# A change to a kernel

A Trainium2 kernel in raw Bass. Each change is traced through the code before it is run; then its result is given, and at the end why.

## The inputs

From the reference program:

~~~python
D_MODEL = 1024
BATCH = 1
SEQ = 256
DEPTH = 2
N_A_LAYERS = DEPTH // 2
N_B_LAYERS = DEPTH - N_A_LAYERS
GLA_HEADS = 4
GLA_KEY_DIM = D_MODEL // 2
GLA_VAL_DIM = D_MODEL
GLA_HK = GLA_KEY_DIM // GLA_HEADS
GLA_HV = GLA_VAL_DIM // GLA_HEADS
GLA_GATE_RANK = 16
GLA_GATE_NORM = 16.0
GLA_CHUNK = 64
A_PROJ = 2 * GLA_KEY_DIM + 2 * GLA_VAL_DIM + GLA_GATE_RANK
SWA_HEAD_DIM = 64
SWA_Q_HEADS = D_MODEL // SWA_HEAD_DIM
SWA_GROUP = 8
SWA_KV_HEADS = SWA_Q_HEADS // SWA_GROUP
WINDOW = 128
BLOCK = 128
KV_PROJ = 2 * SWA_KV_HEADS * SWA_HEAD_DIM
REL_BUCKETS = 32
REL_MAX_DIST = 128
D_FF = 4 * D_MODEL
EPS = 1e-6
NEG = -1e30
DEPTH_2 = 1
GRID_W = 64
HEAD_DIM_A = 128
N_Q_HEADS_A = 8
N_KV_HEADS_A = 2
ROPE_THETA = 10000.0
Q_BLOCK = 128
HEAD_DIM_B = 64
N_HEADS_PER_DIL = 4
DIL_PAIRS = ((128, 1), (512, 4), (2048, 16))
N_HEADS_B = N_HEADS_PER_DIL * len(DIL_PAIRS)
BAND_BLOCK = 64
N_REL_BUCKETS = 32
REL_MAX_DIST_2 = 1024
D_FF_2 = 4 * D_MODEL
D_PLE = 256
NORM_EPS = 1e-6
def setup_inputs(seed=0):
    out = dict(first_inputs(seed))
    for name, value in second_inputs(seed + 1).items():
        if name != "x":
            out[name + "_2"] = value
    return out
def setup_inputs(seed=0):
    import zlib
    import numpy as np
    out = dict(_drawn_inputs(seed))
    spreads = {}
    factors = {'a_onorm': 5.153,
     'kv_norm': 8.0,
     'b_sinks': 6.324,
     'ln_mlp': 3.58,
     'ln_final': 2.669,
     'norm_mix_g_2': 4.493,
     'b_gate_2': 8.0,
     'q_norm_g_2': 8.0,
     'k_norm_g_2': 8.0,
     'norm_ple_g_2': 62.84,
     'norm_mlp_g_2': 3.688}
    for name, (base, spread) in spreads.items():
        noise = np.random.default_rng([zlib.crc32(name.encode()), seed]).standard_normal(out[name].shape)
        drawn = base * np.exp(spread * noise) if base else spread * noise
        out[name] = __import__('jax').numpy.asarray(drawn.astype(out[name].dtype))
    for name, factor in factors.items():
        out[name] = (out[name] * factor).astype(out[name].dtype)
    return out
~~~

## The kernel

This version passes the check below. Parts that the changes do not touch are left out, as marked.

~~~python
from contextlib import ExitStack
import concourse.bass as bass
from concourse import mybir
import numpy as np
ALU = mybir.AluOpType
ACT = mybir.ActivationFunctionType
F32 = mybir.dt.float32
F32R = mybir.dt.float32r
I32 = mybir.dt.int32
AX = mybir.AxisListType.X
T, D, FF = 256, 1024, 4096
EPS = 1e-6
# ... lines 13 to 15 left out
    def then_inc(self, *a):
        return self
# ... lines 18 to 22 left out
class Marks:
# ... lines 24 to 29 left out
        self.n, self.used, self.held, self.met, self.before = {}, {}, {}, {}, {}
# ... lines 31 to 34 left out
    def up(self, name, key=0, step=1):
        self.n[name] = self.n.get(name, 0) + step
        self.value[name, key] = (name, self.n[name])
        return self.sem(name), step
    def up_dma(self, name, key=0):
        return self.up("d_" + name, key, 16)
    def at(self, name, key=0):
        if not self.counted:
            return self.value.get((name, key), (name, 0))
        return self.value[name, key]
    def dma(self, name, key=0):
        return self.at("d_" + name, key)
    def due(self, who, *events):
        for name, v in events:
            if v and self.met.get((who, name), 0) < v:
                self.met[who, name] = v
                yield self.sem(name), v
    def take(self, tile, *ns):
        if not self.counted:
            self.before[tile] = [self.held[n] for n in ns if n in self.held]
            self.used[ns[0]] = self.used.get(ns[0], 0) + 1
            self.tile[tile] = ns[0], self.used[ns[0]], self.before[tile]
            for n in ns:
                self.held[n] = tile
        return self.banks[:, ns[0], :]
    def bank(self, tile):
        return self.banks[:, self.tile[tile][0] if tile in self.tile else 0, :]
# ... lines 62 to 70 left out
    def filled(self, tile):
        return self.sem("ps%d_full" % self.tile[tile][0]), 1
    def emptied(self, tile):
        return self.sem("ps%d_read" % (self.tile[tile][0] if tile in self.tile else 0)), 1
    def full(self, tile):
        b, n, _ = self.tile.get(tile, (0, 0, 0))
        return "ps%d_full" % b, n
    def empty(self, tile):
        b, n, _ = self.tile.get(tile, (0, 0, 0))
        return "ps%d_read" % b, n
def run_all(*gens):
    gens = [(g, n) for g, n in gens]
    while gens:
        for it in list(gens):
# ... lines 85 to 94 left out
class Views:
    def __init__(self, S, A):
        self.S, self.A = S, A
        M, RR, xs = S["M"], S["RR"], S["xs"]
        self.M, self.x, self.xs, self.G, self.RB, self.st = M, S["x"], xs, S["G"], S["RB"], S["st"]
# ... lines 100 to 132 left out
        self.KTA = M[:, 12288:12800]
        self.SA = self.QA[:, :, 0:1024]
        self.SB = M[:, 4608:6656].rearrange("p (c n) -> p c n", c=2)
        self.BG, self.BG2 = M[:, 12800:13824], M[:, 6656:7680]
        self.PT = M[:, 0:512].rearrange("p (c n) -> p c n", c=2)
        self.PW = M[:, 4096:6144].rearrange("p (c n) -> p c n", c=2)
        self.SG = M[:, 6144:8192].rearrange("p (c n) -> p c n", c=2)
    def up_r(self, n):
        return self.M[:, 1024 + 512 * (n % 4):1536 + 512 * (n % 4)]
    def u_part(self, n, part):
        i, o = (n // 2) % 2, (n % 2) * 2
        return self.uT[i][part][:, o:o + 2, :].rearrange("p k t -> p (k t)")
    def two(self, part, k2):
        return part[:, k2:k2 + 2, :].rearrange("p k t -> p (k t)")
    def sw_s(self, p):
        return self.M[:, 2816 + 768 * (p % 3):3584 + 768 * (p % 3)].rearrange("p (h k) -> p h k", h=2)
    def sw_v(self, p):
        return self.M[:, 5120 + 768 * (p % 2):5888 + 768 * (p % 2)].rearrange("p (h k) -> p h k", h=2)
    def di_s(self, c):
        return self.M[:, 4608 + c * 1536:6144 + c * 1536]
    def di_p(self, j):
        return self.M[:, 7680 + 768 * j:8448 + 768 * j]
    def di_c(self, i):
        return self.S["cc"][:, 8 * i:8 * i + 8]
    def fu_c(self, h):
        return self.S["cc"][:, 32 + 8 * (h % 3):40 + 8 * (h % 3)]
    def q_scale(self, h, sign):
        a = (56 if sign > 0 else 72) + h
        return self.S["cc"][:, a:a + 9:8]
    def fu_s(self, h):
        return self.M[:, 512 * (h % 3):512 * (h % 3) + 512]
    def fu_p(self, h):
        return self.M[:, 1536 + 512 * (h % 2):2048 + 512 * (h % 2)]
# ... lines 166 to 171 stand in the diff
    if s in (1, 5):
        return K.empty(("pa" if s == 1 else "po", 512 * n, c))
    if s == 3:
        return K.empty(("pr", n, c))
    return K.empty(("dn", {2: 0, 4: 1, 6: 2}[s], n, c))
def all_x(K, s):
    return [x_ready(K, s, c, n) for c in range(2) for n in range(2)]
def gains_ready(K, s):
    return K.at("g_both") if s == 4 else K.empty(("g", 0 if s == 0 else 1))
def tensor_program(pe, K, V):
    A, x, ident = V.A, V.x, V.ident
    hT, yT, uT, oB = V.hT, V.yT, V.uT, V.oB
    turn = {"misc": 0, "acc": 0, "block": 0}
    count = {"qk": 0}
    def misc():
        turn["misc"] += 1
        return 4 + (turn["misc"] - 1) % 4
    def misc_pair():
        turn["misc"] += turn["misc"] % 2
        return misc(), misc()
    def acc_pair():
        turn["acc"] += 1
        n = (turn["acc"] - 1) % 2
        return [2 * n, 2 * n + 1]
    def due(*events):
        return K.due("pe", *events)
    def take(tile, *banks):
        b = K.take(tile, *banks)
        for w in due(*K.vacant(tile)):
            pe.wait_ge(*w)
        return b
    def mm(out, lhsT, rhs, start, stop):
        return pe.matmul(out, lhsT, rhs, start=start, stop=stop, skip_group_check=True)
# ... lines 205 to 207 left out
    def prod(out, sh, sl, mh, ml, first, last):
        mm(out, sh, mh, first, False)
        mm(out, sh, ml, False, False)
        return mm(out, sl, mh, False, last)
# ... lines 212 to 214 left out
    def stand_high(out, j, hi, cols, xT, ks, ready, first):
        for k in ks:
            await_(K.at("w_hi", (0, k // 2) if j == 0 and k < 4 else j), ready(k))
            mm(out, hi[:, k, cols], xT[0][:, k, :], first and k == ks[0], False)
            mm(out, hi[:, k, cols], xT[1][:, k, :], False, False)
    def stand_low(out, j, lo, cols, xT, ks, last):
        for k in ks:
            await_(K.at("w_lo", (0, k // 2) if j == 0 and k < 4 else j))
            t = mm(out, lo[:, k, cols], xT[0][:, k, :], False, last and k == ks[-1])
# ... lines 224 to 229 left out
    def weights_move(out, j, hi, lo, cols, xT, tok, ks, k0, ready, first, last):
        for k in ks:
            await_(K.at("w_hi", j), ready(k))
            mm(out, xT[0][k][:, tok], hi[:, k - k0, cols], first and k == ks[0], False)
            mm(out, xT[1][k][:, tok], hi[:, k - k0, cols], False, False)
        for k in ks:
            await_(K.at("w_lo", j))
            t = mm(out, xT[0][k][:, tok], lo[:, k - k0, cols], False, last and k == ks[-1])
        return t
    def block(src, kt, n):
        j = turn["block"]
        turn["block"] += 1
        if not K.counted:
            K.blocks.append((src, kt, n))
# ... lines 244 to 246 left out
    def gemm_a(name, w, c0, n, xT, ready, hook=None, after=None):
        kt = xT[0].shape[1]
        for f in range(0, n, 256):
# ... lines 250 to 252 left out
            b = take(tile, misc())
# ... lines 254 to 271 left out
            t.then_inc(*K.filled(tile))
# ... lines 273 to 276 left out
    def gemm_up(name, w, c0, n, ready, hook=None):
        def part(b, i, j, hi, lo, ks):
            for k in ks:
                await_(K.at("w_hi", j), ready(k))
                mm(b[:, i, :], hi[:, k, 128 * i:128 * i + 128], V.hT2[:, k, :], k == 0, False)
            await_(K.at("w_lo", j))
            for k in ks:
                t = mm(b[:, i, T:2 * T], lo[:, k, 128 * i:128 * i + 128], hT[0][:, k, :], False, k == 7)
            return t
        blocks = []
        for f in range(0, n, 256):
# ... lines 288 to 291 left out
            blocks.append((tile, b, j, hi, lo))
# ... lines 293 to 298 left out
            if not hook:
                t.then_inc(*K.filled(tile))
                K.value["w_used", j] = K.full(tile)
                yield
        for tile, b, j, hi, lo in blocks if hook else []:
            for i in range(2):
                t = part(b, i, j, hi, lo, range(4, 8))
            t.then_inc(*K.filled(tile))
            K.value["w_used", j] = K.full(tile)
            yield
    def gemm_b(name, w, c0, n, xT, ready, pairs=None, short=()):
        xT = xT if isinstance(xT[0], list) else [k_tiles(part) for part in xT]
        kt = len(xT[0])
        for f in range(0, n, 512):
            m = min(512, n - f)
            per = min(kt, SLOT // m)
            bs = acc_pair() if pairs is None else [2 * pairs, 2 * pairs + 1]
            bank = {}
            for k0 in range(0, kt, per):
                j, hi, lo = block(w[k0 * 128:(k0 + per) * 128, c0 + f:c0 + f + m], per, m)
                for c in range(2):
# ... lines 320 to 325 left out
                    if k0 + per == kt:
                        t.then_inc(*K.filled(tile))
# ... lines 328 to 335 left out
        K.value[name, key] = K.at("w_used", turn["block"] - 1)
    def norm_turn(s, k2):
        if s == 0:
            for k in (2 * k2, 2 * k2 + 1):
# ... lines 340 to 344 left out
                t.then_inc(*K.filled(("n0", k)))
            return
        tile = ("nt", s, k2)
        b = take(tile, 2 * (k2 - 2) if s in (1, 2, 3, 5) and k2 > 1 else 4 + k2 if s == 2 else misc())
# ... lines 349 to 354 left out
        t.then_inc(*K.filled(tile))
# ... lines 356 to 365 left out
    def rows_scale(s):
        tile = ("rbt", s)
        b = take(tile, misc())
        for w in due(K.at("dg", s), K.at("ones")):
            pe.wait_ge(*w)
        mm(b[:, 0:256], V.S["ones"][:, :], V.S["dg"][:, :, :].rearrange("p c t -> p (c t)"), True, True).then_inc(
            *K.filled(tile))
    def turn_parts(name, src, half, ready):
        for i in range(2):
            k2 = 4 * half + 2 * i
            tile = (name, half, i)
            b = take(tile, misc())
# ... lines 378 to 383 left out
            t.then_inc(*K.filled(tile))
# ... lines 385 to 392 left out
    def mlp(l, up, down, s, after):
# ... lines 394 to 411 left out
        def last_chunk(c4):
            blocks, up_parts = [], [k_tiles(part) for part in uT[c4 % 2]]
            for kk in range(2):
                k0 = c4 * 4 + kk * 2
                blocks.append(block(down[k0 * 128:k0 * 128 + 256, :], 2, D))
            for n, c in ((0, 0), (0, 1), (1, 0), (1, 1)):
# ... lines 418 to 420 left out
                for kk, (j, hi, lo) in enumerate(blocks):
# ... lines 422 to 425 left out
                t.then_inc(*K.filled(("dn", l, n, c)))
# ... lines 427 to 430 left out
        for c4 in range(7):
            run_all((up_chunk(c4 + 1), 1))
            if c4 == 6:
                last_use("hT_free", {1: 2, 3: 4, 5: 6}[s])
            down_chunk(c4)
        last_chunk(7)
    def spin(n):
        for w in due(K.at("ones")):
            pe.wait_ge(*w)
        for _ in range(n):
            mm(K.banks[:, 3, 0:128], V.S["ones"][:, :], V.S["ones"][:, :], True, True)
    spin(7)
    tile = ("g", 0)
    b = take(tile, 0)
    for w in due(K.dma("id"), K.dma("g0")):
        pe.wait_ge(*w)
    tr(b[:, 0:16], V.M[0:16, 0:128]).then_inc(*K.filled(tile))
    norm_early(0)
    spin(4)
    W = A["a_w_in"][0]
    kdt, kt_, qt, VV, AT, ST = V.kdt, V.kt, V.qt, V.V, V.AT, V.ST
    def after_qk(f):
        if f == 256:
            rows_scale(0)
        count["qk"] += 1
    g = gemm_a(("qk",), W, 0, 1024, hT, h_ready(0), lambda: norm_rest(0), after_qk)
    for _ in range(4):
        next(g)
    run_all((gemm_a(("glr",), W, 3072, 16, hT, h_ready(0)), 1))
    tile = ("g", 1)
    b = take(tile, misc())
    for w in due(K.dma("g16", 6)):
# ... lines 463 to 479 stand in the diff
            b = take(tile, misc())
            for w in due(K.empty(("glr", 0)), K.dma("gk2")):
                pe.wait_ge(*w)
            for j in range(2):
# ... lines 484 to 494 stand in the diff
        yield
        yield
    def attn_gla():
        for h2 in range(2):
            tile = ("kdt", h2)
            b = take(tile, misc())
            for w in due(K.at("kd")):
                pe.wait_ge(*w)
            for j in range(2):
                h = 2 * h2 + j
                for c in range(2):
                    t = tr(b[:, j * 256 + c * 128:j * 256 + c * 128 + 128],
                           V.kd[:, h * 256 + c * 128:h * 256 + c * 128 + 128])
            t.then_inc(*K.filled(tile))
            yield
            tile = ("at", h2)
            b = take(tile, misc())
            for w in due(K.at("kt"), K.at("qt")):
                pe.wait_ge(*w)
            for j in range(2):
                h = 2 * h2 + j
                for c in range(2):
                    sl = slice(h * 256 + c * 128, h * 256 + c * 128 + 128)
                    t = mm(b[:, j * 256 + c * 128:j * 256 + c * 128 + 128], kt_[:, sl], qt[:, sl], True, True)
            t.then_inc(*K.filled(tile))
            yield
        v_ready = [K.empty(("v", f, c)) for f in (0, 512) for c in range(2)]
        def states(h2, *chunks):
            banks_ = [take(("gs", c, h2), misc()) for c in chunks]
            for w in due(K.empty(("kdt", 1)), *v_ready):
                pe.wait_ge(*w)
            for j in range(2):
                h = 2 * h2 + j
                for c, b in zip(chunks, banks_):
                    rows = slice(64 * (c % 2), 64 * (c % 2) + 64)
                    t = mm(b[:, j * 256:j * 256 + 256],
                           kdt[rows, h * 256 + (c // 2) * 128:h * 256 + (c // 2) * 128 + 128],
                           VV[rows, c // 2, h * 256:h * 256 + 256], True, True)
                    if j == 1:
                        t.then_inc(*K.filled(("gs", c, h2)))
# ... lines 535 to 541 left out
        for c2 in range(2):
            for h2 in range(2):
                tile = ("o", c2, h2)
                b = take(tile, misc())
                for w in due(K.empty(("at", 1)), K.empty(("gs", 2 * c2, 1))):
                    pe.wait_ge(*w)
                for j in range(2):
                    h = 2 * h2 + j
                    mm(b[:, j * 256:j * 256 + 256], AT[:, h * 256 + c2 * 128:h * 256 + c2 * 128 + 128],
                       VV[:, c2, h * 256:h * 256 + 256], True, False)
                    for c in (2 * c2, 2 * c2 + 1):
                        if c:
                            rows = slice(64 * (c % 2), 64 * (c % 2) + 64)
                            t = mm(b[rows, j * 256:j * 256 + 256], qt[:, h * 256 + c * 64:h * 256 + c * 64 + 64],
                                   ST[:, (c - 1) * 1024 + h * 256:(c - 1) * 1024 + h * 256 + 256], False, True)
                t.then_inc(*K.filled(tile))
# ... lines 558 to 604 left out
    t.then_inc(*K.filled(("q2",)))
    K.value["w_used", jq] = K.full(("q2",))
    rows_scale(2)
    kv_part(0, range(4, 8)).then_inc(*K.filled(("kk",)))
    kv_part(1, range(4, 8)).then_inc(*K.filled(("vt",)))
# ... lines 610 to 612 left out
    def scores(p):
# ... lines 614 to 619 left out
        for j in range(2):
            r0 = 64 * j
            mm(w_[:, j, 0:128], V.QT[r0:r0 + 64, p, 0:128], V.KT[r0:r0 + 64, kv, 0:128], True, True)
            t = mm(w_[:, j, 128:384], V.QT[r0:r0 + 64, p, 128:256], V.KT[r0:r0 + 64, kv, :], True, True)
        t.then_inc(*K.filled(tile))
    def turned(p):
# ... lines 626 to 634 left out
        t.then_inc(*K.filled(tile))
    def values(p):
# ... lines 637 to 644 left out
        for h in range(2):
            mm(w_[rows[h], 0:128], v0, v[:, h, 0:128], True, True)
        for h in range(2):
            mm(w_[rows[h], 128:256], v0, v[:, h, 128:256], True, False)
        for h in range(2):
            t = mm(w_[rows[h], 128:256], v1, v[:, h, 256:384], False, True)
        t.then_inc(*K.filled(tile))
    def v_turned():
# ... lines 653 to 657 left out
        t.then_inc(*K.filled(("kv",)))
    def window():
# ... lines 660 to 671 left out
    def q_products():
        for f in (256, 512, 768):
            j, hi, lo = block(A["b_w_q"][0][:, f:f + 256], 8, 256)
            for i in range(2):
# ... lines 676 to 678 left out
                t.then_inc(*K.filled(tile))
                yield
            K.value["w_used", j] = K.full(tile)
    def projection():
        w, o_parts = A["b_w_out"][0], [k_tiles(part) for part in oT]
        for k0, n in ((0, 0), (0, 1), (4, 0), (4, 1)):
            j, hi, lo = block(w[k0 * 128:k0 * 128 + 512, 512 * n:512 * n + 512], 4, 512)
            for c in range(2):
# ... lines 687 to 693 left out
                if k0:
                    t.then_inc(*K.filled(tile))
                elif c:
# ... lines 697 to 700 left out
    mix = window()
# ... lines 702 to 716 left out
    def di_scores(i):
# ... lines 718 to 723 left out
        for j, g in ((0, 2), (0, 0), (1, 1), (0, 1), (1, 2), (1, 0)):
# ... lines 725 to 728 left out
            t = mm(b[:, 768 * j + 256 * g:768 * j + 256 * g + 256], V.QB[r, 2 * g + p, c * 128:c * 128 + 128],
# ... lines 730 to 732 left out
        t.then_inc(*K.filled(tile))
    def di_turned(i, j):
# ... lines 735 to 742 left out
        t.then_inc(*K.filled(tile))
    def di_values(i):
# ... lines 745 to 752 left out
        for n in range(6):
            for j in range(2):
                hh = 4 * (n // 2) + 2 * p + j
                t = mm(b[64 * j:64 * j + 64, c * 128:c * 128 + 128], V.VB[:, n % 2, hh * 64:hh * 64 + 64],
                       V.di_p(j)[:, n * 128:n * 128 + 128], n == 0, n == 5)
        if c == 1:
            t.then_inc(*K.filled(tile))
# ... lines 760 to 762 left out
    def rotated(h2):
# ... lines 764 to 771 left out
        t.then_inc(*K.filled(tile))
    def fu_scores(h):
# ... lines 774 to 777 left out
        for c in range(2):
            t = mm(b[:, c * 256:c * 256 + 256], V.QTA[:, h * 256 + c * 128:h * 256 + c * 128 + 128],
                   V.KTA[:, (h // 4) * 256:(h // 4) * 256 + 256], True, True)
        t.then_inc(*K.filled(tile))
    def fu_turned(h):
# ... lines 783 to 791 left out
        t.then_inc(*K.filled(tile))
    def fu_values(h):
# ... lines 794 to 798 left out
        for kt in range(2):
            t = mm(b[:, 0:256], V.QA[:, kt, 1280 + (h // 4) * 128:1408 + (h // 4) * 128],
                   p[:, kt * 256:kt * 256 + 256], kt == 0, kt == 1)
        t.then_inc(*K.filled(tile))
# ... lines 803 to 886 left out
    t.then_inc(*K.filled(("pT",)))
# ... lines 888 to 893 left out
    for f in (0, 512):
        bs = acc_pair()
        tiles = [(("pg", i), take(("pg", i), misc() if i == 4 else bs[LAST[i][0]])) + LAST[i]
                 for i in range(5) if LAST[i][1] // 512 * 512 == f]
        for k0 in (0, 4):
            j, hi, lo = block(A["w_ple_gate_2"][0][k0 * 128:k0 * 128 + 512, f:f + 512], 4, 512)
            for tile, b, c, n0, n1 in tiles:
                t = weights_move(b[:, 0:n1 - n0], j, hi, lo, slice(n0 - f, n1 - f), h_parts, slice(c * 128, c * 128 + 128),
                                 range(k0, k0 + 4), k0, ready, k0 == 0, k0 == 4)
                if k0:
                    t.then_inc(*K.filled(tile))
# ... lines 905 to 910 left out
    b = take(tile, misc())
    weights_move(b[:, 0:256], j, hi, lo, slice(0, 256), [k_tiles(part) for part in pT], slice(128, 256), range(2), 0,
                 lambda k: K.empty(("pT",)), True, True).then_inc(*K.filled(tile))
def vector_program(dve, K, V):
    A, M, x, xs, G, RB, st = V.A, V.M, V.x, V.xs, V.G, V.RB, V.st
    S, hT, yT, oB = V.S, V.hT, V.yT, V.oB
# ... lines 917 to 919 left out
    def due(*events):
        return K.due("dve", *events)
    def tt(out, a, b, op):
        return dve.tensor_tensor(out, a, b, op)
    def ts(out, a, s1, s2, op0, op1):
        if s2 is None:
# ... lines 926 to 944 left out
    def take(beside=0):
        block["i"] += 1
        lows_to(block["i"] + 1)
    def early():
        lows_to(block["i"] + 2)
    def gemm_a(n, evac, hook=None):
        for f in range(0, n, 256):
# ... lines 952 to 955 left out
            elif n - f > 128:
# ... lines 957 to 971 left out
    def norm_lows(s, k2, col, lo, hi):
        b = K.bank(("nt", s, k2))
        for j in range(2):
            k = 2 * k2 + j
            t = stt(lo[:, k, :], b[:, j * 256:j * 256 + 256], G[:, col + k:col + k + 1], hi[:, k, :].bitcast(F32),
# ... lines 977 to 1014 left out
    def rows_scale(s):
# ... lines 1016 to 1018 left out
        dve.tensor_copy(RB[:, 0:256], b[:, 0:256])
        dve.tensor_copy(RB[:, 256:512], b[:, 0:256]).then_inc(*K.emptied(("rbt", s)))
# ... lines 1021 to 1052 left out
    def mlp(l, s, after):
        state = {"n": 0, "late": []}
        def fill(n):
            tile = ("up", l, n // 2 * 2, n % 2 * 256)
# ... lines 1057 to 1064 left out
            state["late"].append(n)
# ... lines 1066 to 1110 left out
    first_low(2)
    block["lo"] = 1
    lows_to(2)
    squares(0, *all_x(K, 0))
    bc, e1, qt, kt_, kd, O, ST, AT = V.bc, V.e1, V.qt, V.kt, V.kd, V.O, V.ST, V.AT
    ev = {}
    def ev_qk(f):
        if f == 0:
            diagonals(0)
        if f == 256:
            rows_scale(0)
        for f2 in {0: [], 256: [0, 256]}.get(f, [f]):
            tile = ("qk", f2)
            for w in due(K.full(tile), *rb(0)):
                dve.wait_ge(*w)
            stt(M[:, 2 * f2:2 * f2 + 512], K.bank(tile), 128 ** -0.5 if f2 < 512 else 1.0, RB[:, :], ALU.mult,
                ALU.mult).then_inc(*K.emptied(tile))
        count["qk"] += 1
    def ev_glr(f):
        for w in due(K.full(("glr", 0))):
            dve.wait_ge(*w)
        tt(V.glr, K.bank(("glr", 0))[0:16, 0:256], RB[0:16, 0:256], ALU.mult).then_inc(*K.emptied(("glr", 0)))
    g = gemm_a(1024, ev_qk)
    for _ in range(4):
        next(g)
    def glr():
        take()
        ev_glr(0)
        yield
    run_all((glr(), 1))
    for w in due(K.full(("g", 1))):
        dve.wait_ge(*w)
    dve.tensor_copy(G[:, 16:76], K.bank(("g", 1))[:, 0:60]).then_inc(*K.emptied(("g", 1)))
# ... lines 1144 to 1158 stand in the diff
            for w in due(K.full(tile), K.at("g_both")):
                dve.wait_ge(*w)
            for j in range(2):
                h = 2 * h2 + j
# ... lines 1163 to 1175 stand in the diff
        d = step(tt(e1, bc, e1, ALU.subtract))
# ... lines 1177 to 1183 stand in the diff
        for h in range(4):
            sl = slice(h * 256, h * 256 + 256)
            t = dve.tensor_tensor_scan(bc[:, sl], S["scan"][:, :], e1[:, sl], 0.0, ALU.mult, ALU.add)
        t.then_inc(*K.up("g_cum"))
        yield
        b3 = bc.rearrange("p (g t) -> p g t", t=64)
        for w in due(K.at("g_cum")):
            dve.wait_ge(*w)
        tt(kd.rearrange("p (g t) -> p g t", t=64), b3, b3[:, :, 63:64].broadcast_to([128, 16, 64]),
           ALU.subtract).then_inc(*K.up("g_rest"))
        yield
        while count["qk"] < 4:
            yield
        for w in due(K.at("ebl"), *[K.empty(("qk", f)) for f in range(0, 1024, 256)]):
            dve.wait_ge(*w)
        tt(qt, qt, V.qT, ALU.mult).then_inc(*K.up("qt"))
        yield
        for w in due(K.at("g_ek")):
            dve.wait_ge(*w)
        tt(kt_, kt_, V.kT, ALU.mult).then_inc(*K.up("kt"))
        for w in due(K.at("g_ekd")):
            dve.wait_ge(*w)
        tt(kd, kd, V.kT, ALU.mult).then_inc(*K.up("kd"))
        yield
    def ev_gate(f, m, c):
        tile = ("gt", f, c)
        for w in due(K.at("gt_sig", (f, c))):
            dve.wait_ge(*w)
        stt(V.GT[:, c, f:f + m], K.bank(tile), st[:, 4 + c:5 + c], xs[:, c, 0:512], ALU.mult, ALU.mult).then_inc(
            *K.emptied(tile))
    def attn_gla():
        for h2 in range(2):
            yield
            tile = ("at", h2)
# ... lines 1218 to 1258 left out
        gain = S["onorm"].rearrange("p (a n) -> p a n", a=1).broadcast_to([128, 2, 256])
# ... lines 1260 to 1315 left out
    dve.tensor_copy(RB[:, 0:256], K.bank(("rbt", 2))[:, 0:256]).then_inc(*K.emptied(("rbt", 2)))
    for w in due(K.full(("kk",)), m_free, *rb(2)):
        dve.wait_ge(*w)
    for g in range(2):
        for half in range(2):
            t = tt(V.KT[64 * half:64 * half + 64, g, :], K.bank(("kk",))[64 * g:64 * g + 64, 0:256],
                   RB[64 * g:64 * g + 64, 0:256], ALU.mult)
# ... lines 1323 to 1326 left out
    def soft(p):
# ... lines 1328 to 1338 left out
        nskb = S["nsink"][:, 2 * p:2 * p + 2].rearrange("p (a h) -> p a h", a=1).broadcast_to([128, 2, 2])
# ... lines 1340 to 1362 left out
    def window():
# ... lines 1364 to 1376 left out
    mix = window()
    for _ in halves(3):
        next(mix)
    at = 0
# ... lines 1381 to 1408 left out
    def ev_k(f):
# ... lines 1410 to 1412 left out
        tt(M[:, 1536 + 2 * f:2048 + 2 * f], K.bank(tile), RB[:, :], ALU.mult).then_inc(*K.emptied(tile))
    def ev_q(f):
# ... lines 1415 to 1417 left out
        stt(M[:, 2 * f:2 * f + 512], K.bank(tile), 0.125, RB[:, :], ALU.mult, ALU.mult).then_inc(*K.emptied(tile))
    def rope():
        s = st[:, 32:64]
        for c in range(2):
# ... lines 1422 to 1431 left out
            def turn(h, sin, cos):
                sn = sin[:, c, :].rearrange("p (a b d) -> p a b d", a=2, b=2)
                n = h.stop - h.start
                for bb in range(2):
                    for aa in range(2):
                        w_ = sn[:, aa:aa + 1, bb, :].broadcast_to([128, n, 32])
# ... lines 1438 to 1441 left out
                return step(tt(X3[:, h, :], X3[:, h, :], cos[:, c:c + 1, :].broadcast_to([128, n, 128]), ALU.mult))
# ... lines 1443 to 1673 left out
def scalar_program(act, K, V):
    A, M, x, xs, G, st, S = V.A, V.M, V.x, V.xs, V.G, V.st, V.S
# ... lines 1676 to 1679 left out
    def due(*events):
        return K.due("act", *events)
# ... lines 1682 to 1697 left out
    def take(beside=0):
        i = block["i"]
        block["i"] += 1
        highs_to(i + 3 - beside)
    def early():
        highs_to(block["i"] + 3)
    def gemm_a(n, evac, hook=None):
        for f in range(0, n, 256):
# ... lines 1706 to 1709 left out
            elif n - f > 128:
# ... lines 1711 to 1725 left out
    def norm_highs(s, k2, col, hi):
        b = K.bank(("nt", s, k2))
        for j in range(2):
            k = 2 * k2 + j
            t = copy(hi[:, k, :], b[:, j * 256:j * 256 + 256], scale=G[:, col + k:col + k + 1])
# ... lines 1731 to 1780 left out
            tile = ("up", l, n // 2 * 2, n % 2 * 256)
# ... lines 1782 to 1849 left out
    def ev_gate(f, m, c):
# ... lines 1851 to 1854 left out
        last_gate.append(K.empty(tile))
    def attn_gla():
        for h2 in range(2):
# ... lines 1858 to 1934 left out
    def window():
# ... lines 1936 to 1957 left out
    mix = window()
# ... lines 1959 to 2152 left out
        for w in due(K.at("rstd", ("end", c)), K.at("x_gain", (c, n))):
            act.wait_ge(*w)
        copy(s, s, scale=st[:, 48 + c:49 + c]).then_inc(*K.up("y_first", (c, n)))
    for w in due(K.at("y_first", (1, 1))):
        act.wait_ge(*w)
    act.dma_start(A["out"][0, 128:256, 512:1024], V.SG[:, 1, 512:1024]).then_inc(*K.up_dma("out", 3))
def pool_program(pool, K, V):
    A, M, st, S = V.A, V.M, V.st, V.S
    def due(*events):
        return K.due("pool", *events)
    def ts(out, a, s1, s2, op0, op1):
        if s2 is None:
            return pool.tensor_scalar(out, a, s1, None, op0)
        return pool.tensor_scalar(out, a, s1, s2, op0, op1)
    def tt(out, a, b, op):
        return pool.tensor_tensor(out, a, b, op)
    def rstd(s, at, *events):
        for w in due(K.at("ssq_a", s), K.at("ssq_d", s), *events):
            pool.wait_ge(*w)
        ts(st[:, 2:4], st[:, 0:2], 1.0 / D, EPS, ALU.mult, ALU.add).then_inc(*K.up("mean", s))
        for w in due(K.at("mean", s)):
            pool.wait_ge(*w)
        return tt(st[:, at:at + 2], st[:, 2:4], S["half"][:, :], ALU.pow)
    def eighth(s):
        for w in due(K.at("rstd", s)):
            pool.wait_ge(*w)
        ts(st[:, 6:8], st[:, 4:6], 0.125, None, ALU.mult, None).then_inc(*K.up("p8", s))
    def squared(s):
        for w in due(K.at("rstd", s)):
            pool.wait_ge(*w)
        tt(st[:, 6:8], st[:, 4:6], st[:, 4:6], ALU.mult).then_inc(*K.up("rstd2", s))
    def memset(name, ap, v):
        pool.memset(ap, v).then_inc(*K.up(name))
# ... lines 2186 to 2192 stand in the diff
    pool.memset(V.AT, 0.0).then_inc(*K.up("at_zero"))
    for i, h in enumerate((slice(0, 512), slice(512, 1024), slice(1024, 2048))):
        for w in due(K.dma("w0", 0) if i == 2 else K.dma("w_first")):
            pool.wait_ge(*w)
        pool.tensor_copy(V.hi[:, 0, h], V.raw[:, 0, h]).then_inc(*K.up("w_hi_p", i))
        K.value["w_hi", (0, i) if i < 2 else 0] = K.at("w_hi_p", i)
    rstd(0, 4).then_inc(*K.up("rstd", 0))
    eighth(0)
    for w in due(K.dma("tab", 1)):
# ... lines 2202 to 2210 stand in the diff
        "p g t -> p (g t)")).then_inc(*K.up("ebl"))
    for w in due(K.at("o_ssq")):
        pool.wait_ge(*w)
    ts(st[:, 16:24], st[:, 8:16], 1.0 / 256, EPS, ALU.mult, ALU.add).then_inc(*K.up("mean", "o"))
    for w in due(K.at("mean", "o")):
        pool.wait_ge(*w)
    tt(st[:, 24:32], st[:, 16:24], S["half8"], ALU.pow).then_inc(*K.up("o_rstd"))
    rstd(1, 4).then_inc(*K.up("rstd", 1))
    squared(1)
    rstd(2, 4).then_inc(*K.up("rstd", 2))
    eighth(2)
    for w in due(K.dma("bc", 3)):
        pool.wait_ge(*w)
    ts(S["nsink"][:, :], S["sink"], -1.0, None, ALU.mult, None).then_inc(*K.up("nsink"))
    for p in range(8):
        c = S["cc"][:, 32 * (p % 3):32 * (p % 3) + 32]
        skb = S["sink"][:, 2 * p:2 * p + 2].rearrange("p (a h) -> p a h", a=1).broadcast_to([128, 2, 2])
        for w in due(K.at("sw_max", p)):
            pool.wait_ge(*w)
        tt(c[:, 8:12].rearrange("p (b h) -> p b h", b=2), c[:, 4:8].rearrange("p (b h) -> p b h", b=2), skb,
           ALU.add).then_inc(*K.up("sw_sink", p))
    rstd(3, 4).then_inc(*K.up("rstd", 3))
    squared(3)
    for w in due(K.dma("rope", 3), K.dma("bc", 3), K.at("gated", 1), K.at("g_cum")):
        pool.wait_ge(*w)
    qg = S["qg"]
    tt(S["cosq"], S["cos"], qg.rearrange("p (a d) -> p a d", a=1).broadcast_to([128, 2, 128]), ALU.mult)
    q4 = qg.rearrange("p (a b d) -> p a b d", a=2, b=2)
    for c in range(2):
        s4, o4 = [S[name][:, c, :].rearrange("p (a b d) -> p a b d", a=2, b=2) for name in ("sin", "sinq")]
        for bb in range(2):
            t = tt(o4[:, :, bb, :], s4[:, :, bb, :], q4[:, :, 1 - bb, :], ALU.mult)
    t.then_inc(*K.up("tables"))
# ... lines 2244 to 2274 left out
    for c, at in ((0, 54), (1, 44)):
# ... lines 2276 to 2278 left out
def sync_program(sp, K, V):
    A, S, M = V.A, V.S, V.M
    state = {"block": 0}
    def due(*events):
        return K.due("sp", *events)
# ... lines 2284 to 2289 left out
            j = state["block"]
            state["block"] += 1
            src, kt, m = K.blocks[j]
            for w in due(*([K.at("w_lo", j - 3)] if j >= 3 else [])):
                sp.wait_ge(*w)
            dst = V.raw[:, j % 3, 0:kt * m].rearrange("p (k n) -> p k n", k=kt)
            sp.dma_start(dst, src.rearrange("(k p) n -> p k n", p=128)).then_inc(*K.up_dma("w%d" % (j % 3), j))
    def rows(a):
        return a.rearrange("a (k p) -> (a k) p", p=128) if len(a.shape) == 2 else a.rearrange("(k p) -> k p", p=128)
    xd = A["x"].rearrange("a (c p) d -> p (a c) d", p=128)
    for n in range(2):
        load("x%d" % n, 0, V.x[:, :, n * 512:n * 512 + 512], xd[:, :, n * 512:n * 512 + 512])
        w = K.blocks[0][0][512 * n:512 * n + 512, :] if K.blocks else A["a_w_in"][0][0:512, 0:256]
        load("w0" if n else "w_first", 0, V.raw[:, 0, 1024 * n:1024 * n + 1024].rearrange("p (k n) -> p k n", k=4),
             w.rearrange("(k p) n -> p k n", p=128))
    state["block"] = 1
    weights_to(3)
    n = 0
    for i, (name, k) in enumerate((("ln_mlp", 16), ("kv_norm", 8), ("norm_mix_g_2", 8), ("norm_mlp_g_2", 8),
                                   ("norm_ple_g_2", 8), ("a_b_gk", 4), ("ln_final", 8))):
        load("g16", i, M[n:n + k, 15000:15128], rows(A[name]))
        n += k
    load("gk2", 0, S["gk2"][:, :], A["a_w_gk2"][0])
    load("tab", 0, S["tab"][0:32, 0:16], A["rel_table"])
    load("tab", 1, S["tab"][0:32, 16:28], A["rel_bias_2"])
    load("sel", 0, S["sel"], A["c_sel"])
    weights_to(4)
    load("msk", 0, S["mask"][:, :], A["c_mask"])
    weights_to(6)
    for i, (dst, name) in enumerate((("onorm", "a_onorm"), ("qg", "q_norm_g_2"), ("kg", "k_norm_g_2"),
                                     ("sink", "b_sinks"))):
        load("bc", i, S[dst], spread(A[name]))
# ... lines 2322 to 2334 stand in the diff
    for a in range(8):
        weights_to(20 + 3 * a)
        load("bias1", a, V.BS[16 * a:16 * a + 16], bass.AP(tensor=A["scr1"].tensor, offset=127 - 16 * a, ap=[
            [16 * 400, 16], [400, 16], [1, 256]]), K.dma("scr1", 1), K.full(("to", 1, 1)))
    weights_to(60)
    for a in range(8):
        weights_to(61 + 3 * a)
        load("bias2", a, V.BB[16 * a:16 * a + 16], bass.AP(tensor=A["scr2"].tensor, offset=127 - 16 * a, ap=[
            [12 * 528, 16], [528, 12], [1, 384]]), K.dma("scr2", 2), K.empty(("pr", 1, 1)))
    load("lnf", 0, M[:, 0:1024], spread(A["ln_final"]))
    weights_to(109)
    load("bg", 0, V.BG, spread(A["b_gate_2"][:, 0:1024]), K.at("rope", 1))
    weights_to(113)
    load("bg", 1, V.BG2, spread(A["b_gate_2"][:, 1024:2048]), K.full(("dt", 3, 1)))
    weights_to(117)
    load("p", 0, V.PT, A["p_2"][0, 0].rearrange("(c p) n -> p c n", p=128), K.full(("fv", 7)))
    weights_to(127)
    load("fin", 0, M[:, 0:1024], spread(A["final_norm_g_2"]), K.full(("pT",)))
    weights_to(len(K.blocks))
    for c, n in ((0, 0), (0, 1), (1, 0)):
        load("out", 2 * c + n, A["out"][0, c * 128:c * 128 + 128, n * 512:n * 512 + 512],
             V.SG[:, c, n * 512:n * 512 + 512], K.at("y_end" if c else "y_first", (c, n)))
    for name, n in K.n.items():
        if name.startswith("d_"):
            sp.wait_ge(K.sem(name), n)
def build(nc, A):
    with ExitStack() as ctx:
        def sb(name, shape, dt=F32):
            return ctx.enter_context(nc.sbuf_tensor(name, shape, dt))
        A = dict(A)
        A["scr1"] = nc.dram_tensor("scr1", (16, 16, 400), F32, kind="Internal").ap()
        A["scr2"] = nc.dram_tensor("scr2", (16, 12, 528), F32, kind="Internal").ap()
        S = {
            "raw": sb("raw", [128, 3, SLOT]), "hi": sb("whi", [128, NS, SLOT], F32R),
            "lo": sb("wlo", [128, NS, SLOT], F32R),
            "M": sb("M", [128, 18432]), "RR": sb("RR", [128, 9216], F32R), "x": sb("x", [128, 2, D]),
# ... lines 2371 to 2377 stand in the diff
        }
        bcs = S["bcs"]
        S["cos"] = S["rope"][:, 0:256].rearrange("p (c d) -> p c d", c=2)
        S["sin"] = S["rope"][:, 256:512].rearrange("p (c d) -> p c d", c=2)
        S["gk2"] = S["rope"][0:16, :]
        S["cosq"] = S["scan"][:, :].rearrange("p (c d) -> p c d", c=2)
        S["sinq"] = S["bcs"][:, 0:256].rearrange("p (c d) -> p c d", c=2)
        S["sq"] = S["dg"][:, :, :].rearrange("p c t -> p (c t)")
        S["onorm"], S["qg"], S["kg"], S["sink"] = bcs[:, 0:256], bcs[:, 256:384], bcs[:, 384:512], bcs[:, 512:528]
# ... lines 2387 to 2394 stand in the diff
        programs = (tensor_program, vector_program, scalar_program, pool_program, sync_program)
        for _ in range(2):
            K.begin()
            K.blocks = []
            for program in programs:
                program(Dry(), K, V)
        K.begin()
        K.counted = True
        block = ctx.enter_context(nc.Block())
        @block.tensor
        def _(e):
            tensor_program(e, K, V)
        @block.vector
        def _(e):
            vector_program(e, K, V)
        @block.scalar
        def _(e):
            scalar_program(e, K, V)
        @block.gpsimd
        def _(e):
            pool_program(e, K, V)
        @block.sync
        def _(e):
            sync_program(e, K, V)
def constants():
# ... lines 2420 to 2441 stand in the diff
    ang = [(p.astype(np.float32)[:, None] * f[None, :]).astype(np.float32) for p in (t // 64, t % 64)]
    cos, sin = [np.cos(a) for a in ang], [np.sin(a) for a in ang]
    c["c_cos"] = np.concatenate([cos[0], cos[0], cos[1], cos[1]], 1).astype(np.float32)
    c["c_sin"] = np.concatenate([-sin[0], sin[0], -sin[1], sin[1]], 1).astype(np.float32)
    return c
INS = ["x", "a_w_in", "a_w_gk2", "a_b_gk", "a_onorm", "a_w_out", "kv_norm", "w_kv", "b_w_q", "b_sinks", "b_w_out",
       "rel_table", "ln_mix", "ln_mlp", "w_up", "w_down", "ln_final", "p_2", "norm_mix_g_2", "w_in_2", "b_gate_2",
       "q_norm_g_2", "k_norm_g_2", "rel_bias_2", "w_out_a_2", "w_out_b_2", "w_out_2", "norm_mlp_g_2", "w_ff1_2",
       "w_ff2_2", "norm_ple_g_2", "w_ple_gate_2", "w_ple_2", "final_norm_g_2"]
def kernel(**inputs):
    import concourse.bacc as bacc
    from concourse.bass_utils import run_bass_kernel_spmd as run
    nc = bacc.Bacc("TRN2", target_bir_lowering=False, num_devices=1)
    arrays, A = {}, {}
    for name in INS:
        arrays["in_" + name] = np.ascontiguousarray(inputs[name])
    for name, a in constants().items():
        arrays["in_" + name] = a
    for name, a in arrays.items():
        A[name[3:]] = nc.dram_tensor(name, a.shape, mybir.dt.from_np(a.dtype), kind="ExternalInput").ap()
    A["out"] = nc.dram_tensor("out_0", (1, T, D), F32, kind="ExternalOutput").ap()
    build(nc, A)
    r = run(nc, [arrays], core_ids=[0])
    return r.results[0]["out_0"]
~~~

## The check

Each version is built for the chip and then run in the instruction-level simulator with its race detector on. The run must end, and the outputs must be finite and agree with the reference within bounds. A version can fail by a data race, a semaphore race, a deadlock, NaN or inf, wrong values, a read of memory that it has not written, or a refusal by the build. The simulator fills memory that was never written with NaN and refuses most reads of bytes that still belong to an earlier tile. The race detector takes semaphore waits and drains, with what follows from them, as order. Queue order serves between TensorE's matmuls and transposes, except in the row-tile case below; on another engine it does not order a compute instruction's write after an earlier compute instruction's read, whatever the distance. It also counts as data races, when nothing orders them, two engines on one PSUM bank and 32-partition quadrant, reads included; two matmuls from different row tiles of one tiling mode into one bank and quadrant; and two Pool instructions in which different Q7 cores both read or both write the same 16 partitions, the cores being counted from each operand's start partition. A wait on an engine's compute instruction covers its earlier compute instructions. Most reads of SBUF or PSUM bytes last written under another tensor's name are refused, padding included.

## Change 1, to the kernel above

~~~diff
--- before.py
+++ after.py
@@ -166,6 +166,37 @@
 STEPS = [(p, c) for p in range(2) for c in range(2)]
 LAST = [(0, 0, 512), (1, 0, 512), (0, 512, 1024), (1, 512, 768), (1, 768, 1024)]
 GAIN = {0: 0, 1: 16, 2: 8, 3: 24, 4: 76, 5: 48, 6: 56}
+BUCKETS = (list(range(31, -1, -1)), list(range(15, -1, -1)) + list(range(17, 32)))
+def line_buckets(i):
+    if i == 0:
+        d = 255 - np.arange(383)
+        n = np.maximum(d, 0)
+        large = 16 + (np.log(np.maximum(n, 1) / 16) / np.log(128 / 16) * 16).astype(np.int32)
+        bucket = np.where(n < 16, n, np.minimum(large, 31))
+        valid = (d >= 0) & (d < 128)
+    else:
+        span, dil = ((128, 1), (512, 4), (2048, 16))[i - 1]
+        rel = np.arange(511) - 255
+        n = np.abs(rel)
+        large = 8 + (np.log(np.maximum(n, 1) / 8) / np.log(1024 / 8) * 8).astype(np.int32)
+        bucket = (rel > 0) * 16 + np.where(n < 8, n, np.minimum(large, 15))
+        valid = (rel % dil == 0) & (n <= span // 2)
+    return [int(b) if v else None for b, v in zip(bucket, valid)]
+def line_runs(i):
+    dil = (1, 1, 4, 16)[i]
+    order = BUCKETS[1 if i else 0]
+    places = [(m, order.index(b)) for m, b in enumerate(line_buckets(i)) if b is not None]
+    runs = []
+    for m, col in places:
+        if runs and runs[-1][2] == col and runs[-1][3] in (None, "same"):
+            runs[-1][1] += 1
+            runs[-1][3] = "same"
+        elif runs and dil == 1 and runs[-1][3] in (None, "next") and runs[-1][2] + runs[-1][1] == col:
+            runs[-1][1] += 1
+            runs[-1][3] = "next"
+        else:
+            runs.append([m, 1, col, None])
+    return [(m, n, dil, col, kind == "next") for m, n, col, kind in runs]
 def x_ready(K, s, c, n):
     if s == 0:
         return K.dma("x%d" % n)
@@ -463,17 +494,13 @@
         pe.wait_ge(*w)
     tr(b[:, 0:60], V.M[0:60, 15000:15128]).then_inc(*K.filled(tile))
     tabs, sel = V.S["tabs"], V.S["sel"]
-    def line(i):
-        tile = ("br", i)
-        b = take(tile, misc())
+    def lines():
+        b = take(("br",), misc())
         for w in due(K.at("tabs", 3), K.dma("sel")):
             pe.wait_ge(*w)
-        if i == 0:
-            t = mm(b[:, 0:383], tabs[:, 0:128], sel[:, 0:383], True, True)
-        else:
-            t = mm(b[0:64, 0:511], tabs[:, 64 + 64 * i:128 + 64 * i], sel[:, 511 * i - 128:511 * i + 383],
-                   True, True)
-        t.then_inc(*K.filled(tile))
+        mm(b[:, 0:32], tabs[:, 0:128], sel[:, 0:32], True, True)
+        mm(b[:, 32:63], tabs[:, 128:256], sel[:, 32:63], True, True)
+        mm(b[0:64, 63:94], tabs[:, 256:320], sel[:, 32:63], True, True).then_inc(*K.filled(("br",)))
     def gates():
         for h2 in range(2):
             tile = ("gate", h2)
@@ -484,11 +511,10 @@
                 h = 2 * h2 + j
                 t = mm(b[:, j * 256:j * 256 + 256], V.S["gk2"][:, h * 128:h * 128 + 128], V.glr, True, True)
             t.then_inc(*K.filled(tile))
-            line(h2)
+            if h2:
+                lines()
             yield
         for i in range(4):
-            if i < 2:
-                line(2 + i)
             yield
         while count["qk"] < 4:
             yield
@@ -1144,15 +1170,11 @@
     for w in due(K.empty(("g", 1))):
         dve.wait_ge(*w)
     tt(G[:, 76:84], G[:, 40:48], G[:, 68:76], ALU.mult).then_inc(*K.up("g_both"))
-    def line(i):
-        tile = ("br", i)
-        for w in due(K.full(tile)):
-            dve.wait_ge(*w)
-        if i == 0:
-            t = dve.tensor_copy(M[:, 14336:14719], K.bank(tile)[:, 0:383])
-        else:
-            t = dve.tensor_copy(M[0:64, 14336 + 512 * i:14847 + 512 * i], K.bank(tile)[0:64, 0:511])
-        t.then_inc(*K.emptied(tile))
+    def lines():
+        for w in due(K.full(("br",))):
+            dve.wait_ge(*w)
+        dve.tensor_copy(S["lines"][:, 0:63], K.bank(("br",))[:, 0:63])
+        dve.tensor_copy(S["lines"][0:64, 63:94], K.bank(("br",))[0:64, 63:94]).then_inc(*K.emptied(("br",)))
     def gates():
         for h2 in range(2):
             tile = ("gate", h2)
@@ -1163,13 +1185,13 @@
                 t = ts(bc[:, h * 256:h * 256 + 256], K.bank(tile)[:, j * 256:j * 256 + 256], G[:, 64 + h:65 + h], None,
                        ALU.add, None)
             t.then_inc(*K.emptied(tile))
-            line(h2)
+            if h2:
+                lines()
             yield
         for w in due(K.empty(("gate", 0)), K.empty(("gate", 1))):
             dve.wait_ge(*w)
         stt(e1, bc, -1.0, bc, ALU.mult, ALU.max).then_inc(*K.up("g_abs"))
         low = step(ts(bc, bc, 0.0, None, ALU.min, None))
-        line(2)
         yield
         for w in due(K.at("g_ln"), low):
             dve.wait_ge(*w)
@@ -1177,7 +1199,6 @@
         for w in due(d):
             dve.wait_ge(*w)
         d = step(ts(e1, e1, 1.0 / 16.0, None, ALU.mult, None))
-        line(3)
         yield
         for w in due(d, K.at("scan_one")):
             dve.wait_ge(*w)
@@ -2186,7 +2207,6 @@
         for w in due(K.at(name)):
             pool.wait_ge(*w)
     memset("ones", S["ones"][:, :], 1.0)
-    memset("tab_end", S["tab"][32:33, :], -1e30)
     memset("half", S["half_"][:, :], -0.5)
     memset("scan_all", S["scan"][:, :], 1.0)
     memset("scan_one", S["scan"][:, :].rearrange("p (c t) -> p c t", t=64)[:, :, 0:1], 0.0)
@@ -2202,9 +2222,27 @@
         pool.wait_ge(*w)
     for i in range(4):
         n, a, h = (8, 0, 16) if i == 0 else (16, 64 + 64 * i, 4)
-        t = S["tab"][0:33, 0 if i == 0 else 12 + 4 * i:16 + 4 * i]
+        t = S["tab"][:, 0 if i == 0 else 12 + 4 * i:16 + 4 * i]
         pool.tensor_copy(S["tabs"][:, a:a + n * h].rearrange("p (a h) -> p a h", h=h),
-                         t.rearrange("p (a h) -> p a h", a=1).broadcast_to([33, n, h])).then_inc(*K.up("tabs", i))
+                         t.rearrange("p (a h) -> p a h", a=1).broadcast_to([32, n, h])).then_inc(*K.up("tabs", i))
+    for w in due(K.full(("g", 1))):
+        pool.wait_ge(*w)
+    for i in range(3):
+        pool.memset(M[0:128 if i < 2 else 64, 14336 + 512 * i:14847 + 512 * i], -1e30).then_inc(*K.up("line_none", i))
+    for w in due(K.empty(("br",)), K.at("line_none", 2)):
+        pool.wait_ge(*w)
+    for i in range(4):
+        for w in due(*([K.at("line", i - 1)] if i else [])):
+            pool.wait_ge(*w)
+        p, at, col = ((0, 128), (0, 64), (64, 128), (0, 64))[i], (14336, 14848, 14848, 15360)[i], (0, 32, 32, 63)[i]
+        for m, n, dil, c, in_row in line_runs(i):
+            out = M[p[0]:p[1], at + m:at + m + (n - 1) * dil + 1:dil]
+            if in_row:
+                in_ = S["lines"][p[0]:p[1], col + c:col + c + n]
+            else:
+                in_ = S["lines"][p[0]:p[1], col + c:col + c + 1].broadcast_to([p[1] - p[0], n])
+            t = pool.tensor_copy(out, in_)
+        t.then_inc(*K.up("line", i))
     for w in due(K.at("g_eq")):
         pool.wait_ge(*w)
     pool.tensor_copy(S["ebl"][:, :], V.qt.rearrange("p (g t) -> p g t", t=64)[:, :, 63:64].rearrange(
@@ -2322,13 +2360,13 @@
     weights_to(7)
     for i in range(2):
         load("scr1", i, bass.AP(tensor=A["scr1"].tensor, offset=8 * i * (16 * 400 + 1),
-                                ap=[[16 * 400 + 1, 8], [400, 16], [1, 383]]), M[:, 14336:14719], K.empty(("br", 0)))
+                                ap=[[16 * 400 + 1, 8], [400, 16], [1, 383]]), M[:, 14336:14719], K.at("line", 0))
     for g in range(3):
         if g < 2:
             weights_to(8 + g)
         load("scr2", g, bass.AP(tensor=A["scr2"].tensor, offset=4 * g * 528,
                                 ap=[[12 * 528 + 1, 16], [528, 4], [1, 511]]),
-             M[0:64, 14848 + 512 * g:15359 + 512 * g], K.empty(("br", g + 1)))
+             M[64 * (g % 2):64 * (g % 2) + 64, 14848 + 512 * (g // 2):15359 + 512 * (g // 2)], K.at("line", g + 1))
     for n in range(2):
         load("rope", 2 * n, S["cos"][:, n, :], A["c_cos"][n * 128:n * 128 + 128, :], K.full(("gate", 1)))
         load("rope", 2 * n + 1, S["sin"][:, n, :], A["c_sin"][n * 128:n * 128 + 128, :])
@@ -2371,7 +2409,7 @@
             "xs": sb("xs", [128, 2, D]), "ident": sb("ident", [128, 128]), "rope": sb("rope", [128, 512]),
             "scan": sb("scan", [128, 256]), "mask": sb("mask", [128, 128], I32),
             "G": sb("G", [128, 84]), "ones": sb("ones", [128, 128]), "dg": sb("dg", [128, 2, 128]),
-            "RB": sb("RB", [128, 512]), "tab": sb("tab", [33, 28]),
+            "RB": sb("RB", [128, 512]), "tab": sb("tab", [32, 28]),
             "st": sb("st", [128, 64]), "cc": sb("cc", [128, 96]), "ebl": sb("ebl", [128, 16]),
             "half_": sb("half_", [128, 10]), "bcs": sb("bcs", [128, 528]),
             "nsink": sb("nsink", [128, 16]),
@@ -2387,8 +2425,9 @@
         S["half"] = S["half_"][:, 0:2]
         S["half8"] = S["half_"][:, 0:8]
         S["half10"] = S["half_"][:, 0:10]
-        S["sel"] = S["M"][0:33, 12288:14204]
-        S["tabs"] = S["M"][0:33, 16900:17220]
+        S["sel"] = S["M"][0:32, 12288:12351]
+        S["tabs"] = S["M"][0:32, 16900:17220]
+        S["lines"] = S["M"][:, 17220:17314]
         banks = ctx.enter_context(nc.psum_tensor("ps", [128, 8, 512], F32))
         V = Views(S, A)
         K = Marks(nc, ctx, banks)
@@ -2420,22 +2459,9 @@
     c = {"c_ident": np.eye(128, dtype=np.float32)}
     j, i = np.arange(128)[:, None], np.arange(128)[None, :]
     c["c_mask"] = ((j <= i) & (j // 64 == i // 64)).astype(np.int32)
-    sel = np.zeros((33, 383 + 3 * 511), np.float32)
-    d = 255 - np.arange(383)
-    n = np.maximum(d, 0)
-    large = 16 + (np.log(np.maximum(n, 1) / 16) / np.log(128 / 16) * 16).astype(np.int32)
-    bucket = np.where(n < 16, n, np.minimum(large, 31))
-    valid = (d >= 0) & (d < 128)
-    for m in range(383):
-        sel[bucket[m] if valid[m] else 32, m] = 1.0
-    for g, (window, dil) in enumerate(((128, 1), (512, 4), (2048, 16))):
-        rel = np.arange(511) - 255
-        n = np.abs(rel)
-        large = 8 + (np.log(np.maximum(n, 1) / 8) / np.log(1024 / 8) * 8).astype(np.int32)
-        bucket = (rel > 0) * 16 + np.where(n < 8, n, np.minimum(large, 15))
-        valid = (rel % dil == 0) & (n <= window // 2)
-        for m in range(511):
-            sel[bucket[m] if valid[m] else 32, 383 + 511 * g + m] = 1.0
+    sel = np.zeros((32, 63), np.float32)
+    for m, b in enumerate(BUCKETS[0] + BUCKETS[1]):
+        sel[b, m] = 1.0
     c["c_sel"] = sel
     f = np.power(np.float32(10000.0), -np.arange(0, 64, 2, dtype=np.float32) / np.float32(64))
     t = np.arange(256)
~~~

### Trace

1. The hunks in order.
- New helpers `BUCKETS`, `line_buckets`, `line_runs` give runs (m, n, dil, col, in_row).
- PE: four `line(i)` tiles become one tile `("br",)` with three matmuls, called at h2 = 1, so the `misc()` rotation shifts.
- DVE: `lines()` makes two copies from that bank into `S["lines"]`.
- Pool: the `tab_end` memset goes, `tabs` copies use 32 partitions, three -1e30 memsets (`line_none`) and the run copies (`line`) are added.
- SP: `scr1` and `scr2` loads wait on `line`, and the g = 1 source moves to partitions 64:128.
- `tab` is [32, 28], `sel` is M[0:32, 12288:12351], `lines` is M[:, 17220:17314], `c_sel` is (32, 63).

2. Selection and shapes. `BUCKETS[0]` has 32 entries. `BUCKETS[1]` has 16 + 15 = 31, and the total 63 matches `sel`. Can bucket 16 occur for i > 0, making `order.index` fail? It needs rel > 0 with n = 0, which is impossible. The matmuls have K = 32 and write columns 0:32 (M = 128), 32:63 (`tabs[:, 128:256]`, groups 1 and 2 on partitions 0:64 and 64:128) and 63:94 (`tabs[:, 256:320]`, M = 64). The `tabs` offsets a are 0, 128, 192, 256, which agrees. Each has start and stop set, and a later start clears bits only, so earlier columns keep their data. All three read partitions 0:32, one row tile.

3. PSUM handshake. `take(("br",), misc())` waits for vacancy. The last matmul increments `filled`, and matmuls complete in program order. DVE waits `K.full(("br",))`, reads [:, 0:63] and [0:64, 63:94], both written, and increments `emptied` on the second copy, which covers the first. Three fewer `misc()` turns move later tiles to other banks, with waits derived in `take`. Do the "gs" tiles of different row tiles still get separate banks? `banks_` takes consecutive `misc()` values, so they do. `K.vacant` and other fixed-bank takes are left out.

4. Values of `line_runs`. Line 0: valid m are 128..255 (d = 127..0). Bucket 31 has col 0, and the high-d places form "same" runs. Take a single-place run with kind None: a following equal col makes it "same", col + 1 makes it "next". For a "next" run ending at col c followed by another c, the first branch compares the run's first col and kind, fails, and a new run starts at c: correct. Line 2, dil 4: the places are m = 3, 7, ..., 507 (rel = -252..252), consecutive entries 4 apart, matching the step `dil`. Line 3: rel = -240..240 gives m = 15..495, step 16. The largest index 510 lies inside the 511 columns. Columns: col + c is at most 32 + 30 = 62 and 63 + 30 = 93, and line 3 reads only partitions 0:64. The values equal those of the old one-hot product.

5. Memset coverage. i = 0: M[0:128, 14336:14847]; i = 1: M[0:128, 14848:15359]; i = 2: M[0:64, 15360:15871]. The DMA sources are 14336:14719, then g = 0 [0:64, 14848:15359], g = 1 [64:128, 14848:15359], g = 2 [0:64, 15360:15871]. All are written under the name M before the read.

6. Does memset 1 collide with the `g16` staging at M[0:60, 15000:15128]? The PE transpose waits `K.dma("g16", 6)` and increments `full(("g", 1))`, and Pool waits `K.full(("g", 1))` before the memsets. The reader is finished, and the loads before it too. Earlier users of 14336:15871 and 17220:17314 in the Views lines are left out. The old version wrote 14336:16383 at a similar point, and `tabs` ends at 17220.

7. Removed `tab_end` memset: it carried only its own increment. The ACT side had no shown wait on it. The `tabs` copies still wait `K.dma("tab", 1)`, and row 32 is no longer read.

8. Pool against Pool, memsets. Memsets 0, 1 and 2 follow each other with no wait, all starting at partition 0, so core k writes partitions 16k..16k+15 in each. The `tabs` copies before them also start at 0. No two cores share a 16-partition group. The wait `K.at("line_none", 2)` = 3 orders all three before the copies.

9. Pool against Pool, run copies. Line 1 uses partitions 0:64, line 2 uses 64:128, line 3 uses 0:64. Counted from the operand start, core 0 handles partitions 64..79 in line 2, where core 4 handled them in line 0 and in the memsets. Is that ordered? `K.at("line", i - 1)` is awaited before each line, and a wait on the last copy covers the earlier Pool instructions. Inside one line all copies share a start partition and write disjoint columns. Reads of `lines` by the same core are harmless.

10. The neighbour after the loop. Line 3 (start 0, partitions 0:64) is followed by the `ebl` copy, which reads `V.qt` (inside M or RR, definition left out) on 128 partitions from 0 and waits only `g_eq`. Against line 3: same cores on 0:64. Against line 2 (partitions 64:128, cores 0..3 versus 4..7): the wait on `line` 2 before line 3 has ordered it. The suspicion closes on that wait.

11. Deadlock? Pool blocks on `empty(("br",))`. That needs DVE `lines()`, which needs PE `lines()`, which needs `tabs` 3 (Pool, earlier in the queue) and `d_sel`. DVE before that needs `rstd` 0 and `p8`, issued by Pool earlier. `full(("g", 1))` precedes `gates` on PE. SP waits `line` 0 after `weights_to(7)`. Blocks 0 and 1 are qk and 2 is glr, so the gates need only blocks already issued. PE may interleave `gates` with blocks 3, 4 and later ones, and that interleaving is left out. `lines()` comes in the second `gates` step. The old g = 0 load waited for ("br", 1) at that same point, but after `weights_to(8)`; now the stall there comes with blocks 0..6 issued. A hang needs PE, DVE or ACT to require block 7 before the second step, which the printed lines do not show.

12. Later writers of the line region. The `scr1`/`scr2` DMAs now read later than before. Their completion is awaited by `bias1` and `bias2` much later. Whether a GLA tile overwrites 14336:15871 or 17220:17314 is in lines left out. `lines` is read by Pool before `ebl`, which DVE awaits before `qt`, so later DVE and downstream writes are ordered.

13. Weighing. No printed line gives a certain fault. The riskiest new access is the line 2 copy on partitions 64:128 by shifted Q7 cores, closed by `K.at("line", i - 1)`, followed by the memset over the `g16` staging, closed by `K.full(("g", 1))`. What remains possible rests on unseen lines: bank rotation, region reuse and the SP stall. The forecast is a pass.

Verdict before the run: it passes the check (chance of passing: 77 in 100).

### Result

The version passed the check. It also gave the right result on a Trainium2 chip.

## Why change 1 passed

A near version failed with a data race:

~~~text
RaceCondition: Serialization hazard (Pool instruction with Q7 core 4 reading SBUF partitions 64-79 then Pool instruction with Q7 core 0 reading SBUF partitions 64-79): the earlier instruction is Pool instruction #40 and engine Pool is only synchronized with Pool instructions through #23 when the current instruction issues; two Q7 cores both reading, or both writing, the same 16 SBUF partitions at the same time can corrupt data and hang the Pool engine (seen on trn2 hardware). Make the Pool engine wait for the earlier instruction's completion before it issues the current one.
Earlier instruction:
[cut]
~~~

From that version to this one:

~~~diff
--- before.py
+++ after.py
@@ -2233,4 +2233,6 @@
         pool.wait_ge(*w)
     for i in range(4):
+        for w in due(*([K.at("line", i - 1)] if i else [])):
+            pool.wait_ge(*w)
         p, at, col = ((0, 128), (0, 64), (64, 128), (0, 64))[i], (14336, 14848, 14848, 15360)[i], (0, 32, 32, 63)[i]
         for m, n, dil, c, in_row in line_runs(i):
~~~

The delicate place is the Pool run-copy loop. Line 0 uses `p = (0, 128)` and line 2 uses `p = (64, 128)`. The deciding rule comes from the check and the message: cores are counted from each operand's start partition, and two Q7 cores must not both read, or both write, the same 16 partitions unordered. Partitions 64..79 fall to core 4 in line 0 (64 / 16) and to core 0 in line 2. The message names exactly that: core 4 reading 64-79, then core 0 reading 64-79, so the pair is likely a line 0 copy and the first line 2 copy, both reading `S["lines"]`. Disjoint columns (0:32 against 32:63) do not help, since the rule goes by partition.

The near version waited only `K.empty(("br",))` and `K.at("line_none", 2)` before the loop, which orders nothing inside it. The added `K.at("line", i - 1)` wait makes line 2 start after line 1's last copy, which covers line 0.

The Trainium skill's "GPSIMD Engine Reference" says consecutive Pool instructions are no barrier between cores. The read-read hazard comes from the message. On trn2 this has been seen to corrupt data and hang the engine, as the message says; the near version was not run on a chip.

The trace in hindsight. Step 9 decided it: core 0 against core 4 on partitions 64..79, closed by `K.at("line", i - 1)`. The near version's message names those cores and partitions.

Step 11's "with blocks 0..6 issued" depends on the loop bound of `weights_to`, which is left out. The call `weights_to(len(K.blocks))`, with `K.blocks[j]` read inside, fits a loop that stops below n, so that `weights_to(7)` before the new stall issues blocks up to 6.

Steps 3, 6, 10, 11 and 12 rested partly on left-out lines (`K.vacant`, the Views, the interleaving of `gates`). The pass settles those doubts for this run: bank rotation, region reuse and the SP stall raised no race or hang.

To carry over. When a change adds Pool instructions whose operands start at different partitions, count the Q7 cores from each start partition and check that a wait for the earlier one's completion, or an explicit drain, on the Pool engine separates any two in which different cores both read, or both write, the same 16 partitions.
